# A change to a kernel

A Trainium2 kernel in raw Bass. Each change is traced through the code before it is run; then its result is given, and at the end why.

## The inputs

From the reference program:

~~~python
D_MODEL = 1024
BATCH = 1
SEQ = 256
DEPTH = 2
MEM_LEN = 256
EPS = 1e-6
Q_BLOCK = 128
A_HEADS = 8
A_QK_DIM = 64
A_V_DIM = 2 * A_QK_DIM
A_WIDTH = A_HEADS * A_V_DIM
B_WIDTH = D_MODEL // 2
CONV_W = 3
C_HEADS = 12
C_DIM = 128
C_WIDTH = C_HEADS * C_DIM
X_HEADS = 4
X_DIM = 128
X_WIDTH = X_HEADS * X_DIM
EVEN_MIX = A_WIDTH + B_WIDTH + X_WIDTH
ODD_MIX = C_WIDTH + X_WIDTH
EVEN_IN = 4 * A_WIDTH + 4 * B_WIDTH + 2 * X_WIDTH
ODD_IN = 4 * C_WIDTH + C_HEADS + 2 * X_WIDTH
DEPTH_2 = 1
GRID_W = 64
CTX_LEN = 256
HEAD_DIM = 64
ATTN_HEADS = 8
ATTN_KV_HEADS = 2
GQA_GROUP = ATTN_HEADS // ATTN_KV_HEADS
RET_HEADS = 8
ATTN_WIDTH = ATTN_HEADS * HEAD_DIM
KV_WIDTH = ATTN_KV_HEADS * HEAD_DIM
RET_WIDTH = RET_HEADS * HEAD_DIM
MIX_WIDTH = ATTN_WIDTH + RET_WIDTH
IN_PROJ_WIDTH = ATTN_WIDTH + 2 * KV_WIDTH + 4 * RET_WIDTH
FFN_HIDDEN = -(-8 * D_MODEL // (3 * 256)) * 256
N_MOD = 6
QBLOCK = 128
RET_CHUNK = 128
ROPE_BASE = 10000.0
ATTN_SCALE = HEAD_DIM ** -0.5
def setup_inputs(seed=0):
    out = dict(first_inputs(seed))
    for name, value in second_inputs(seed + 1).items():
        if name != "x":
            out[name + "_2"] = value
    return out
def setup_inputs(seed=0):
    import zlib
    import numpy as np
    out = dict(_drawn_inputs(seed))
    spreads = {}
    factors = {'e_norm_g': 3.112,
     'e_a_q_norm_g': 8.0,
     'e_a_k_norm_g': 8.0,
     'e_a_out_norm_g': 7.789,
     'e_b_conv_b': 8.0,
     'e_x_q_norm_g': 8.0,
     'e_x_k_norm_g': 8.0,
     'e_mem_norm_g': 8.0,
     'o_norm_g': 8.0,
     'o_c_q_norm_g': 8.0,
     'o_c_k_norm_g': 8.0,
     'o_x_q_norm_g': 8.0,
     'o_x_k_norm_g': 8.0,
     'o_mem_norm_g': 8.0,
     'g_post_mix_2': 200.0,
     'g_pre_ffn_2': 86.31,
     'g_post_ffn_2': 190.879,
     'q_norm_g_2': 64.0,
     'k_norm_g_2': 64.0,
     'ctx_2': 3.382,
     'c_ctx_2': 3.86,
     'b_mod_2': 8.0,
     'g_pre_mix_2': 8.0,
     'ret_decay_fwd_2': 8.0,
     'ret_decay_bwd_2': 8.0}
    for name, (base, spread) in spreads.items():
        noise = np.random.default_rng([zlib.crc32(name.encode()), seed]).standard_normal(out[name].shape)
        drawn = base * np.exp(spread * noise) if base else spread * noise
        out[name] = __import__('jax').numpy.asarray(drawn.astype(out[name].dtype))
    for name, factor in factors.items():
        out[name] = (out[name] * factor).astype(out[name].dtype)
    return out
~~~

## The kernel

This version passes the check below. Parts that the changes do not touch are left out, as marked.

~~~python
import math
from contextlib import ExitStack
import numpy as np
import concourse.bass as bass
from concourse import mybir
F32 = mybir.dt.float32
F32R = mybir.dt.float32r
ACT = mybir.ActivationFunctionType
ALU = mybir.AluOpType
AX = mybir.AxisListType
P = 128
D = 1024
T = 256
NT = T // P
KT = D // P
CW = 512
SUBK = 2
RAWK = 4
RAW_SLOTS, SPLIT_SLOTS, LEAD = 3, 4, 3
EPS = 1e-6
LAM_INIT = 0.8 - 0.6 * math.exp(-0.3 * 0)
FFN = 2816
EVEN_Y, ODD_Y, MIX_Y = 2048, 2048, 1024
BIG = -1e30
ROW = dict(e_norm=0, e_mem=8, o_norm=16, o_mem=24, pre_mix=32, pre_ffn=40, b_mod=48, c=96, c_ctx=104,
           conv_w=112, conv_b=124)
ROW2 = dict(aq=0, ak=1, aon=2, exq=3, exk=4, cq=5, ck=6, oxq=7, oxk=8)
CONST = {}
def constants():
# ... lines 30 to 39 left out
    at, out = 0, []
# ... lines 41 to 44 left out
    first = np.concatenate(out, axis=1)
# ... lines 46 to 55 left out
    return first, ret, np.ascontiguousarray(np.concatenate([cc, ss], axis=1))
class Step:
    def __init__(self, kind, panel=None, sub=None, h=None, src=None, dst=None, waits=(), xn=None, ready=None,
                 key=None, scale=None, bias=None, half=None, tile=None, gs=None, c=None, h_evac=None, gate=None,
# ... lines 60 to 66 stand in the diff
        self.tile, self.gs, self.c, self.h_evac, self.gate = tile, gs, c, h_evac, gate
        self.gate_tile, self.tiles, self.prev_s, self.part = gate_tile, tiles, prev_s, part
        self.what, self.after, self.rows, self.chunk, self.u, self.ctx = what, after, rows, chunk, u, ctx
        self.prev, self.mod_read, self.bias_done, self.which, self.mod_sb = prev, mod_read, bias_done, which, mod_sb
# ... lines 71 to 76 stand in the diff
class Sub:
    def __init__(self, i, panel, k0, nk, first, last, waits):
        self.i, self.panel, self.k0, self.nk, self.waits = i, panel, k0, nk, waits
        self.first, self.last = first, last
# ... lines 81 to 84 left out
    def __init__(self, type, g, j, tile, ready, gain=None, rows=None, part=0, base=0, kT_sb=None):
        self.type, self.g, self.j, self.tile, self.ready = type, g, j, tile, ready
# ... lines 87 to 90 left out
class Plan:
    def __init__(self):
        self.steps = []
        self.count = {}
        self.subs = []
        self.busy = {}
        self.acc_uses = 0
        self.src = {}
# ... lines 99 to 106 left out
    def tick(self, st, *names):
        for n in names:
            self.count[n] = self.count.get(n, 0) + 1
            st.on[n] = self.count[n]
    def step(self, kind, **kw):
        st = Step(kind, **kw)
        self.steps.append(st)
        return st
    def uses(self, st, bank, by):
        st.free[bank] = self.busy.get(bank)
        self.busy[bank] = (by, st.on[by])
    def next_acc(self, st, by):
        st.acc = self.acc_uses % 2
        st.free["acc"] = self.busy.get(("acc", st.acc))
        self.busy[("acc", st.acc)] = (by, st.on[by])
        self.acc_uses += 1
    def panel(self, w, col, ncols, src, evac, orient="tok", kts=KT, opened=False, order=None, put_off=False, **kw):
        pan = Panel(w, col, ncols, src, orient, kts)
        ev = Step("evac_" + evac, panel=pan, **kw)
# ... lines 126 to 132 stand in the diff
                 "mix": ("sq_ready", "sq_ready", "v_evac", "v_evac"), "ffa": ("tanh_ready", "gate_ready"), "ffb": ("ytmp_ready", "yhi_ready", "y_ready")}
        frees = {"norm": "qk_evac", "copy": "v_evac", "gate": "gate_ready", "conv_h": "v_evac", "conv_c": "conv_u",
                 "conv_b": "v_evac", "conv_z": "gate_ready", "resid": "resid_done", "forget": "forget_in",
                 "rope": "rope_done", "normrope": "norm_mid", "ctxkv": "v_evac", "latkv": "v_evac",
                 "mix": "v_evac", "ffa": "gate_ready", "ffb": "ytmp_ready"}
        pan.ev, pan.ticks, pan.frees = ev, ticks[evac], frees[evac]
        pan.acc = self.acc_uses % 2
        pan.free_acc = self.busy.get(("acc", pan.acc))
        self.acc_uses += 1
        pan.done = 0
        pan.put_off = put_off
        if not opened:
            for a, b in order or [(0, kts)]:
                self.parts(pan, a, b)
        return ev
    def parts(self, pan, first, end):
        for k0 in range(first, end, SUBK):
            nk = min(SUBK, end - k0)
            first = pan.done == 0
            pan.done += nk
            waits = []
# ... lines 154 to 160 stand in the diff
            self.subs.append(sub)
            self.steps.append(Step("sub", sub=sub))
            if sub.last:
                ev = pan.ev
                ev.done, ev.acc = len(self.subs), pan.acc
                self.tick(ev, *pan.ticks)
# ... lines 167 to 173 stand in the diff
                    self.put_off.append(ev)
                    if ev.kind == "evac_rope":
                        self.put_off.append(Step("late_half", first=ev))
# ... lines 177 to 188 left out
    def at(self, pos, make, rank=0):
        self.later.setdefault(max(pos, self.pos), []).append((rank, len(self.steps), make))
    def run_due(self, pos):
        for _, _, make in sorted(self.later.pop(pos, []), key=lambda x: x[0]):
            make()
# ... lines 194 to 212 stand in the diff
        self.heads += 1
        self.pending[h.g] = self.pending.get(h.g, 0) + 1
        kind = h.type
# ... lines 216 to 259 left out
        def due(at, make, rank=0):
# ... lines 261 to 327 left out
        for half in range(2):
            self.at(pos, lambda half=half: make(half))
    def residual(self):
        return [(n, self.count[n]) for n in ("resid_done", "post_done") if n in self.count]
    def load(self, what, after=0, rows=0):
        st = self.step("load", what=what, after=after, rows=rows)
        self.tick(st, "loaded_" + what)
        return st
    def mod(self, pos, chunk, ctx=False, gate=False):
# ... lines 337 to 343 left out
        def out():
# ... lines 345 to 348 left out
            st = self.step("mod_out", chunk=chunk, ctx=ctx, gate=gate, mod_read=self.count["mod_read"],
                           bias_done=self.count.get("bias_done", 0))
# ... lines 351 to 357 left out
def make_plan(stop=None):
    pl = Plan()
    def heads(kind, g, evs, base, n, tile0, gap=4, **kw):
        ready = [(s, e.on[s]) for e in evs for s in ("qk_evac", "v_evac") if s in e.on]
        for j in range(n):
            pl.head(Head(kind, g, j, tile0 + j, ready, **kw), base, gap)
# ... lines 364 to 378 stand in the diff
           pl.panel(W, 1536, CW, "x", "norm", gs=64, dst=("g1", 1)),
           pl.panel(W, 2560, CW, "x", "copy", dst=("g1", 2))]
# ... lines 381 to 385 left out
    evs = [pl.panel(W, 6144, CW, "x", "norm", gs=128, dst=("g0", 0)),
           pl.panel("e_w_mem_kv", 0, CW, "side", "norm", gs=128, dst=("g0", 1)),
           pl.panel("e_w_mem_kv", CW, CW, "side", "copy", dst=("g0", 2))]
# ... lines 389 to 395 stand in the diff
    pl.panel(W, 5120, CW, "x", "conv_b", "col")
    ev = pl.panel(W, 5632, CW, "x", "conv_z", "col", tile=8)
    st = pl.step("conv", gate=ev.on["gate_ready"], v_evac=pl.count["v_evac"])
# ... lines 399 to 414 stand in the diff
    pl.panel(W, 6144, 12, "x", "forget")
    pl.step("forget_log")
    def forget_sum():
        st = pl.step("forget_sum")
# ... lines 419 to 424 left out
    for g in range(3):
# ... lines 426 to 432 left out
        if g == 2:
            st = pl.norm_rows("g2", "g2", ("loaded_ctx", 16))
            pl.step("rope_tables")
# ... lines 436 to 443 stand in the diff
            pl.tick(s, "rows_in", "mask0", "mask1")
            masked["mask1"] = s.on["mask1"]
# ... lines 446 to 454 left out
    outs = [pl.panel("o_w_out", c * CW, CW, "y", "resid", kts=ODD_Y // P, c=c, opened=True) for c in range(2)]
# ... lines 456 to 458 left out
    if stop == 2:
        pl.flush()
# ... lines 461 to 470 stand in the diff
    v_evac = pl.count["v_evac"]
    def ctx_state():
        st = pl.step("ctx_state", v_evac=v_evac)
# ... lines 474 to 485 left out
        st = pl.step("gqa_kT", ready=[("rope_done", lat.on["rope_done"])])
# ... lines 487 to 498 left out
    outs = [pl.panel("w_out_2", c * CW, CW, "y", "mix", kts=MIX_Y // P, c=c, which=0, mod_sb=pl.count["mod_sb"],
# ... lines 500 to 505 left out
    ret_out()
    for o in outs:
# ... lines 508 to 522 stand in the diff
        slot = (j // CW) % 2
# ... lines 524 to 532 stand in the diff
def retention(pl, rq, pos):
    ready = [("rope_done", rq[1].on["rope_done"]), ("v_evac", rq[2].on["v_evac"])]
    turned, queries, scores, out = {}, {}, {}, {}
    def ret_q():
        st = pl.step("ret_q", rope_done=pl.count["rope_done"])
# ... lines 538 to 558 left out
        st = pl.step("ret_norm", half=half, ret_sb=pl.count["ret_sb"])
# ... lines 560 to 562 left out
        st = pl.step("ret_out", half=half, gate_ready=pl.gated[4])
# ... lines 564 to 580 left out
    for st in steps:
# ... lines 582 to 585 left out
        for n, kind, x in held:
# ... lines 587 to 602 left out
def finish(pl):
# ... lines 604 to 611 left out
    for st in pl.steps:
# ... lines 613 to 623 left out
    for st in out:
# ... lines 625 to 637 left out
            st.raw = mod_load
            st.raw.read = ("mod_read", st.on["mod_read"])
    pl.steps, pl.raws = out, raws
# ... lines 641 to 653 stand in the diff
    pl = make_plan(stop)
    ctx = ExitStack()
    with ctx:
# ... lines 657 to 666 left out
        xhi, xlo = (sb(n, [P, KT, T], F32R) for n in ("xhi", "xlo"))
        side_at = place[0]
        shi = sb("shi", [P, KT, T], F32R)
        slo_at = place[0]
        slo = sb("slo", [P, KT, T], F32R)
# ... lines 672 to 675 left out
        g2 = sb("g2", [P, 3072])
        zhi = sb("zhi", [P, 6, T], F32R, at=g2_at)
        zlo = sb("zlo", [P, 6, T], F32R, at=g2_at + 6 * T * 4)
        g0, g1 = sb("g0", [P, 3072]), sb("g1", [P, 3072])
        gates = sb("gates", [P, 16, T])
        h_res = sb("h_res", [P, NT, D])
# ... lines 682 to 685 left out
        scr = sb("scr", [P, 1024])
# ... lines 687 to 696 left out
        cols = sb("cols", [P, P + 9])
# ... lines 698 to 701 left out
        modc = sb("modc", [P, 2, 48])
        mcol = {n: sb("mc_" + n, [P, 8]) for n in ("mix_A", "ctx_A", "ffn_A")}
        small = sb("small", [P, 9, 16])
        half_neg = sb("half_neg", [P, 16])
        mixsq = sb("mixsq", [P, 2, NT])
# ... lines 707 to 724 left out
        rows_of = {"g0": g0[:, 0:2048].rearrange("p (t d) -> p t d", t=NT), "h": h_res[:, :, :],
                   "g2": g2[:, 0:2048].rearrange("p (t d) -> p t d", t=NT),
                   "gates": gflat[:, 0:2048].rearrange("p (t d) -> p t d", t=NT)}
# ... lines 728 to 744 left out
        acc = ctx.enter_context(nc.psum_tensor("acc", [P, 4, CW], F32))
# ... lines 746 to 748 left out
        S = {n: ctx.enter_context(nc.semaphore(n)) for n in SEMS}
        def acc2(a, n=CW):
            return acc[:, 2 * a:2 * a + 2, 0:n]
        def acct(a, n=4):
            return acc[:, 2 * a:2 * a + 2, :].rearrange("p b (c t) -> p (b c) t", t=T)[:, 0:n, :]
# ... lines 754 to 759 left out
        def y_part(k0, n, lo, p0=0, p1=P):
            t = ((yhi, zhi), (ylo, zlo))[lo][k0 >= 16]
            return t[p0:p1, k0 % 16:k0 % 16 + n, :]
        def scale_cols(key):
            if isinstance(key, int):
                return cols[:, key:key + 8]
            return {"mix_A": mcol["mix_A"][:, :], "ctx_A": mcol["ctx_A"][:, :], "ffn_A": mcol["ffn_A"][:, :],
                    "mix_B": modc[:, 0, 0:8], "ctx_B": modc[:, 1, 0:8], "ffn_B": modc[:, 0, 24:32]}[key]
# ... lines 768 to 773 left out
        def _(sp):
            for t in range(NT):
                sp.dma_start(rows_of["g0"][:, t, :], w["x"][0, t * P:(t + 1) * P, :]).then_inc(S[f"loaded_x{t}"], 16)
            for r in pl.raws:
# ... lines 778 to 780 left out
                src = w[r.w][r.row:r.row + r.nk * P, r.col:r.col + r.ncols].rearrange("(k p) n -> p k n", p=P)
# ... lines 782 to 791 left out
        def _(pe):
            mm, tr = nc.tensor.matmul, nc.tensor.transpose
            def wait(pair):
                if pair:
                    pe.wait_ge(S[pair[0]], pair[1])
            def sub(st):
                s, pan = st.sub, st.sub.panel
# ... lines 799 to 803 left out
                if pan.orient == "tok":
                    for t in range(NT):
                        o = acc[:, 2 * pan.acc + t, 0:pan.ncols]
                        for k in range(s.nk):
                            hi, lo = operand(pan.src, s.k0 + k)
                            a, z = s.first and k == 0, s.last and k == s.nk - 1
                            hi, lo = hi[:, t * P:(t + 1) * P], lo[:, t * P:(t + 1) * P]
# ... lines 811 to 813 left out
                else:
                    for c in range(pan.ncols // P):
                        o = acct(pan.acc)[:, c, :]
                        for k in range(s.nk):
                            hi, lo = operand(pan.src, s.k0 + k)
# ... lines 819 to 824 left out
            def setup(st):
                pe.wait_ge(S["loaded_rows"], 16 * 3)
                tr(tp[:, 0:P], rows1, ident)
# ... lines 828 to 838 stand in the diff
                h = st.h
                wait(st.free["tp"])
                for pair in h.ready:
                    wait(pair)
# ... lines 843 to 848 left out
            def scores(st):
                h = st.h
                pe.wait_ge(S["qkT_sb"], st.qkT_sb)
                for b in h.banks:
                    wait(st.free[b])
# ... lines 854 to 1033 left out
        def _(act):
# ... lines 1035 to 1043 left out
            def wait(pair):
                if pair and pair[1] > 0:
                    act.wait_ge(S[pair[0]], pair[1])
            def link(ins):
                chain[0] += 1
                ins.then_inc(S["act_chain"], 1)
                act.wait_ge(S["act_chain"], chain[0])
            def raises(ins, st, name):
                ins.then_inc(S[name], 1)
            def stat(st, i):
                return small[:, 3 * (st.on["rstd_ready"] % 3) + i, :]
            def before_squares(st):
                wait(("ms_ready", st.on["ms_ready"] - 1))
                wait(st.free["scr"])
            def squares(st, parts):
                for t, x in enumerate(parts):
                    ins = f(scr[:, 0:x.shape[1]], x, ACT.Square, accum_out=stat(st, 0)[:, t:t + 1])
                    if t + 1 < len(parts):
                        link(ins)
                ins.then_inc(S["sq_ready"], 1)
            def setup_gains(st):
                act.wait_ge(S["lam_in"], 1)
                f(small[:, 2, 14:16], small[:, 2, 12:14], ACT.Exp).then_inc(S["lam_exp"], 1)
                act.wait_ge(S["cols_sb"], 1)
                f(scol[:, :], cols[:, ROW["c"]:ROW["c"] + 16], ACT.Tanh, scale=0.5).then_inc(S["tanh_c"], 1)
                act.wait_ge(S["gains_ready"], 1)
            def split(st):
                s = st.sub
                raw_wait(act, s.raw)
                if s.i >= SPLIT_SLOTS:
                    act.wait_ge(S["sub_done"], s.i - SPLIT_SLOTS + 1)
                n = s.panel.ncols
# ... lines 1076 to 1102 stand in the diff
                f(scr[:, :].rearrange("p (t n) -> p t n", t=NT), acc2(st.acc), ACT.Square).then_inc(S["sq_ready"], 1)
            def evac_copy(st):
                act.wait_ge(S["sub_done"], st.done)
                if st.dst == ("g2", 2):
                    wait(("cum_out", 16))
                nc.scalar.copy(grp(*st.dst).rearrange("p (t n) -> p t n", t=NT), acc2(st.acc)).then_inc(S["v_evac"], 1)
            def evac_gate(st):
                act.wait_ge(S["sub_done"], st.done)
                n = st.panel.ncols // P
                f(gates[:, st.tile:st.tile + n, :], acct(st.acc, n), ACT.Tanh, scale=0.5).then_inc(S["tanh_ready"], 1)
            def evac_conv_h(st):
                act.wait_ge(S["sub_done"], st.done)
                nc.scalar.copy(g2[:, 0:1024].rearrange("p (c t) -> p c t", t=T), acct(st.acc)).then_inc(S["v_evac"], 1)
            def evac_conv_b(st):
                act.wait_ge(S["sub_done"], st.done)
# ... lines 1118 to 1239 left out
            def evac_mix(st):
                act.wait_ge(S["sub_done"], st.done)
                wait(st.free["scr"])
                f(scr[:, 0:CW], acc2(st.acc)[:, 0, :], ACT.Square, accum_out=mixsq[:, st.c, 0:1])\
                    .then_inc(S["sq_ready"], 1)
                wait(("v_evac", st.on["v_evac"] - 1))
                wait(("sq_ready", st.on["sq_ready"] - 1))
                f(scr[:, 0:CW], acc2(st.acc)[:, 1, :], ACT.Square, accum_out=mixsq[:, st.c, 1:2])\
                    .then_inc(S["sq_ready"], 1)
            def evac_ffb(st):
# ... lines 1250 to 1253 left out
            does = {"setup_gains": setup_gains, "split": split, "rows_norm": rows_norm, "rows_T": rows_T,
                    "evac_norm": evac_norm, "evac_normrope": evac_norm, "evac_copy": evac_copy, "evac_gate": evac_gate,
                    "evac_conv_z": evac_gate, "evac_ffa": evac_gate, "evac_conv_h": evac_conv_h,
                    "evac_conv_b": evac_conv_b, "conv": conv, "forget_log": forget_log, "forget_sum": forget_sum, "qkT": qkT_,
# ... lines 1258 to 1264 stand in the diff
        @block.vector
        def _(dve):
            tt, ts, stt = nc.vector.tensor_tensor, nc.vector.tensor_scalar, nc.vector.scalar_tensor_tensor
            chain = [0]
            def wait(pair):
                if pair and pair[1] > 0:
                    dve.wait_ge(S[pair[0]], pair[1])
            def link(ins):
                chain[0] += 1
                ins.then_inc(S["dve_chain"], 1)
                dve.wait_ge(S["dve_chain"], chain[0])
            def stat(st, i):
                return small[:, 3 * (st.on["rstd_ready"] % 3) + i, :]
# ... lines 1278 to 1280 left out
            def mean_rstd(st, n, size):
                mean(st, n, size)
                wait(("rstd_ready", st.on["rstd_ready"]))
# ... lines 1284 to 1287 left out
                nc.vector.tensor_copy(cols[:, :], tp[:, 0:P + 9]).then_inc(S["cols_sb"], 1)
            def setup_gains(st):
# ... lines 1290 to 1293 left out
                nc.vector.tensor_reduce(small[:, 2, 12:14], prod, AX.X, ALU.add).then_inc(S["lam_in"], 1)
# ... lines 1295 to 1301 left out
                dve.wait_ge(S["lam_exp"], 1)
                stt(neglam[:, :], small[:, 2, 15:16], -LAM_INIT, small[:, 2, 14:15], ALU.add, ALU.subtract)
                dve.wait_ge(S["tanh_c"], 1)
                link(stt(scol[:, :], scol[:, :], 1.0, cols[:, ROW["c"]:ROW["c"] + 16], ALU.add, ALU.mult))
                ts(scol[:, :], scol[:, :], 0.5, None, ALU.mult).then_inc(S["gains_ready"], 1)
                dve.wait_ge(S["gains_ready"], 1)
            def split(st):
                s, n = st.sub, st.sub.panel.ncols
                dve.wait_ge(S["hi_ready"], s.i + 1)
# ... lines 1311 to 1342 stand in the diff
                n, gs = 1024 // st.gs, st.gs
                wait(("sq_ready", st.on["sq_ready"]))
                link(nc.vector.tensor_reduce(stat(st, 0)[:, 0:n], heads_of(scr[:, :], n, gs), AX.X, ALU.add))
                mean(st, n, gs)
            def evac_norm_late(st):
                n, gs = 1024 // st.gs, st.gs
                wait(("rstd_ready", st.on["rstd_ready"]))
                tt(heads_of(grp(*st.dst), n, gs), acc2(st.acc).rearrange("p t (h d) -> p (t h) d", d=gs),
                   across(stat(st, 2)[:, 0:n], [P, n, gs]), ALU.mult).then_inc(S["qk_evac"], 1)
            def evac_gate(st):
                wait(("tanh_ready", st.on["tanh_ready"]))
                n = st.panel.ncols // P
                g = gates[:, st.tile:st.tile + n, :]
                stt(g, g, 1.0, acct(st.acc, n), ALU.add, ALU.mult).then_inc(S["gate_ready"], 1)
# ... lines 1357 to 1376 left out
            def conv(st):
                bb, y = (g2[:, a:a + 1024].rearrange("p (c t) -> p c t", t=T) for a in (1024, 2048))
                wait(("taps_done", 1))
                wait(("v_evac", st.v_evac))
                link(tt(y, y, bb, ALU.mult))
                wait(("gate_ready", st.gate))
                stt(y, y, 0.5, gates[:, 8:12, :], ALU.mult, ALU.mult).then_inc(S["ytmp_ready"], 1)
                wait(("yhi_ready", st.on["yhi_ready"]))
# ... lines 1385 to 1394 stand in the diff
                    .then_inc(S["forget_in"], 1)
            def forget_log(st):
                wait(("forget_in", 1))
                link(ts(fe[:, :, :], fx[:, :, :], -1.0, None, ALU.mult))
                tt(fe[:, :, :], fe[:, :, :], fx[:, :, :], ALU.min).then_inc(S["logf_a"], 1)
            def forget_sum(st):
                wait(("logf_e", 1))
                stt(logf[:, :, :], fx[:, :, :], 0.0, fe[:, :, :], ALU.min, ALU.subtract).then_inc(S["logf_ready"], 1)
# ... lines 1403 to 1496 left out
            def mod(st):
                raw_wait(dve, st.raw)
                half = RAWK // 2
                for k in range(st.part * half, st.part * half + half):
                    for v in range(2 if st.ctx else 1):
                        c = scol[:, 8 * v + RAWK * st.u + k:8 * v + RAWK * st.u + k + 1]
                        src = raw[:, st.raw.i % RAW_SLOTS, k, :]
                        if st.u == 0 and k == 0:
                            ins = ts(macc[:, v, :], src, c, None, ALU.mult)
                        else:
                            ins = stt(macc[:, v, :], src, c, macc[:, v, :], ALU.mult, ALU.add)
# ... lines 1508 to 1512 left out
            def mod_bias(st):
                wait(("bias_in", 16 * st.on["bias_in"]))
                tt(macc[0:1, 0, :], macc[0:1, 0, :], macc[0:1, 1, :], ALU.add).then_inc(S["bias_done"], 1)
            def mod_out(st):
                wait(("mod_ps", st.on["mod_ps"]))
                c = st.chunk
                if st.gate:
                    which = c >= 6
                    dve.wait_ge(S["loaded_post_ffn" if which else "loaded_post_mix"], 16)
                    g = post_gain[which][:, (c % 2) * CW:(c % 2 + 1) * CW]
                    tt(g, tp[:, :], g, ALU.mult).then_inc(S["mod_sb"], 1)
                    return
                for v in range(2 if st.ctx else 1):
                    last = tt(modc[:, v, 4 * c:4 * c + 4], opsum[:, 4 * v:4 * v + 4],
                              cols[:, ROW["b_mod"] + 4 * c:ROW["b_mod"] + 4 * c + 4], ALU.add)
                last.then_inc(S["mod_sb"], 1)
            def mod_cols(st):
# ... lines 1530 to 1537 stand in the diff
                for i, n in enumerate(("q", "k")):
                    g = growb[:, 64 * i:64 * i + 64]
                    def rep(a):
# ... lines 1541 to 1544 left out
            def evac_kv(st):
                ctx_side = st.kind == "evac_ctxkv"
                wait(("sq_ready", st.on["sq_ready"]))
                link(nc.vector.tensor_reduce(stat(st, 0)[:, 0:4], heads_of(scr[:, 0:256], 4, 64), AX.X, ALU.add))
                mean_rstd(st, 4, 64)
                tmp = scr[:, 256:512].rearrange("p (t h d) -> p t h d", t=NT, h=2)
# ... lines 1551 to 1554 left out
                dst = (ctx_k if ctx_side else lat_k).rearrange("p t (h d) -> p t h d", h=2)
# ... lines 1556 to 1647 left out
            def ret_norm(st):
# ... lines 1649 to 1659 left out
                tt(r, r, each(stat(st, 2)[:, 0:8]), ALU.mult).then_inc(S["rn_ready"], 1)
            def ret_out(st):
                wait(("rt_ps", st.on["rt_ps"]))
                z = scr[:, 0:512].rearrange("p (k t) -> p k t", t=T)
                wait(("gate_ready", st.gate_ready))
# ... lines 1665 to 1669 left out
            def evac_mix(st):
                dve.wait_ge(S["sub_done"], st.done)
                wait(("mod_sb", st.mod_sb))
                c = slice(st.c * CW, (st.c + 1) * CW)
                tt(mixed[:, 1, c], acc2(st.acc)[:, 1, :], post_gain[st.which][:, c], ALU.mult).then_inc(S["v_evac"], 1)
# ... lines 1675 to 1683 stand in the diff
                        ALU.mult, ALU.add).then_inc(S["post_done"], 1)
            def evac_ffb(st):
                dve.wait_ge(S["sub_done"], st.done)
                wait(st.free["scr"])
                n = len(st.tiles)
                z = scr[:, 0:n * T].rearrange("p (k t) -> p k t", t=T)
                wait(("gate_ready", st.gate))
# ... lines 1691 to 1712 left out
            def wait(pair):
                if pair and pair[1] > 0:
                    pool.wait_ge(S[pair[0]], pair[1])
# ... lines 1716 to 1801 left out
    named.update(const_first=first_c, const_ret=ret_c, const_rope=rope_c)
# ... lines 1803 to 1811 left out
~~~

## The check

Each version is built for the chip and then run in the instruction-level simulator with its race detector on. The run must end, and the outputs must be finite and agree with the reference within bounds. A version can fail by a data race, a semaphore race, a deadlock, NaN or inf, wrong values, a read of memory that it has not written, or a refusal by the build. The simulator fills memory that was never written with NaN and refuses most reads of bytes that still belong to an earlier tile.

## Change 1, to the kernel above

~~~diff
--- before.py
+++ after.py
@@ -60,7 +60,7 @@
                  gate_tile=None, tiles=None, prev_s=None, part=None, what=None, after=0, rows=0, chunk=None,
                  u=None, ctx=None, prev=None, mod_read=None, bias_done=None, which=None, mod_sb=None,
                  v_evac=None, g=None, rope_done=None, qfb=None, prev_o=None, qkT_sb=None, m_ready=None,
-                 am_ready=None, ret_sb=None, gate_ready=None, first=None, sq_ready=None):
+                 am_ready=None, ret_sb=None, gate_ready=None, first=None, sq_ready=None, both=False, summed=None, q=0):
         self.kind, self.on, self.free = kind, {}, {}
         self.panel, self.sub, self.h, self.src, self.dst, self.waits = panel, sub, h, src, dst, waits
         self.xn, self.ready, self.key, self.scale, self.bias, self.half = xn, ready, key, scale, bias, half
@@ -71,6 +71,7 @@
         self.v_evac, self.g, self.rope_done, self.qfb, self.prev_o = v_evac, g, rope_done, qfb, prev_o
         self.qkT_sb, self.m_ready, self.am_ready, self.ret_sb = qkT_sb, m_ready, am_ready, ret_sb
         self.gate_ready, self.first, self.sq_ready = gate_ready, first, sq_ready
+        self.both, self.summed, self.q = both, summed, q
 class Panel:
     def __init__(self, w, col, ncols, src, orient, kts):
         self.w, self.col, self.ncols, self.src, self.orient, self.kts = w, col, ncols, src, orient, kts
@@ -126,7 +127,7 @@
         ticks = {"norm": ("sq_ready", "ms_ready", "rstd_ready", "qk_evac"), "copy": ("v_evac",),
                  "gate": ("tanh_ready", "gate_ready"), "conv_h": ("v_evac",), "conv_c": ("conv_u",),
                  "conv_b": ("v_evac",), "conv_z": ("tanh_ready", "gate_ready"),
-                 "resid": ("resid_done",), "forget": ("forget_in",),
+                 "resid": ("resid_done", "resid_done", "sq_ready", "sq_ready"), "forget": ("forget_in",),
                  "rope": ("rope_done",), "normrope": ("sq_ready", "ms_ready", "rstd_ready", "norm_mid", "rope_done"),
                  "ctxkv": ("sq_ready", "ms_ready", "rstd_ready", "norm_mid", "v_evac", "rope_done"),
                  "latkv": ("sq_ready", "ms_ready", "rstd_ready", "norm_mid", "v_evac", "rope_done"),
@@ -154,7 +155,7 @@
             if first:
                 waits += [pan.free_acc] if pan.free_acc else []
             if pan.src in self.src:
-                waits.append(("rt_lo", self.src[pan.src] - (k0 < 4)))
+                waits.append(("rt_lo", self.src[pan.src] - 3 + k0 // 2))
             if pan.src == "y":
                 waits.append(("y_ready", max(self.tile_ready[k] for k in range(k0, k0 + nk))))
             sub = Sub(len(self.subs), pan, k0, nk, first, pan.done == pan.kts, waits)
@@ -167,7 +168,7 @@
                 self.busy[("acc", pan.acc)] = (pan.frees, ev.on[pan.frees])
                 scr_by = {"evac_norm": "ms_ready", "evac_rope": "rope_done", "evac_normrope": "rope_done",
                           "evac_ctxkv": "rope_done", "evac_latkv": "rope_done", "evac_ffb": "y_ready",
-                          "evac_mix": "sq_ready"}.get(ev.kind)
+                          "evac_mix": "sq_ready", "evac_resid": "sq_ready"}.get(ev.kind)
                 if scr_by:
                     self.uses(ev, "scr", scr_by)
                 if pan.put_off:
@@ -194,19 +195,31 @@
     def flush(self):
         while self.later:
             self.run_due(min(self.later))
-    def norm_rows(self, src, dst, *waits):
-        st = self.step("rows_norm", src=src, dst=dst, waits=waits)
-        self.tick(st, "sq_ready", "ms_ready", "rstd_ready", "rows_ready")
-        self.uses(st, "scr", "sq_ready")
+    def norm_rows(self, src, dst, *waits, both=False, summed=None):
+        st = self.step("rows_norm", src=src, dst=dst, waits=waits, both=both, summed=summed)
+        if summed is None:
+            self.tick(st, "sq_ready")
+        self.tick(st, "ms_ready", "rstd_ready", "rows_ready")
+        if both:
+            self.tick(st, "rows_ready", "rows_act", "rows_act")
+        if summed is None:
+            self.uses(st, "scr", "sq_ready")
         return st
-    def transposed(self, xn, ready, key, scale, bias=None):
-        for half in range(2):
-            st = self.step("rows_T", xn=xn, ready=ready, key=key, scale=scale, bias=bias, half=half)
+    def transposed(self, norm, key, scale, bias=None):
+        for q in range(4):
+            ready = [(n, norm.on[n] - 1 + q // 2 if norm.both else norm.on[n])
+                     for n in ("rows_ready", "rows_act") if n in norm.on]
+            st = self.step("rows_T", xn=norm.dst, ready=ready, key=key, scale=scale, bias=bias, q=q)
             self.tick(st, "rt_ps", "rt_hi", "rt_lo")
             if bias is not None:
-                self.tick(st, "rt_tmp")
                 self.uses(st, "scr", "rt_lo")
-            self.next_acc(st, "rt_tmp" if bias is not None else "rt_lo")
+                st.ready_cols = self.count["mcol_done"]
+            if q % 2 == 0:
+                self.next_acc(st, "rt_lo")
+                acc = st.acc
+            else:
+                st.acc, st.free["acc"] = acc, None
+                self.busy[("acc", acc)] = ("rt_lo", st.on["rt_lo"])
         self.src[key] = st.on["rt_lo"]
     def head(self, h, pos, gap=4):
         h.n = self.heads
@@ -364,15 +377,15 @@
             base += gap
         return base
     pl.step("setup")
-    st = pl.norm_rows("g0", "g0", ("loaded_x0", 16), ("loaded_x1", 16))
-    pl.transposed("g0", st.on["rows_ready"], "x", ROW["e_norm"])
+    st = pl.norm_rows("g0", "g0", ("loaded_x0", 16), ("loaded_x1", 16), both=True)
+    pl.transposed(st, "x", ROW["e_norm"])
     pl.step("setup_gains")
     W = "e_w_in"
     evs = [pl.panel(W, 0, CW, "x", "norm", gs=64, dst=("g0", 0))]
     stm = pl.norm_rows("h", "h", ("loaded_h", 16))
     evs += [pl.panel(W, 1024, CW, "x", "norm", gs=64, dst=("g0", 1)),
             pl.panel(W, 2048, CW, "x", "copy", dst=("g0", 2))]
-    pl.transposed("h", stm.on["rows_ready"], "side", ROW["e_mem"])
+    pl.transposed(stm, "side", ROW["e_mem"])
     b = heads("A", "g0", evs, pl.pos, 4, 0)
     pl.panel(W, 3072, CW, "x", "gate", "col", tile=0)
     evs = [pl.panel(W, 512, CW, "x", "norm", gs=64, dst=("g1", 0)),
@@ -389,7 +402,7 @@
     b = heads("X", "g0", evs, max(b, pl.pos), 4, 12, gain="ex")
     pl.panel(W, 6656, CW, "x", "gate", "col", tile=12)
     ch = pl.panel(W, 4096, CW, "x", "conv_h", "col")
-    pl.transposed("h", stm.on["rows_ready"], "side", ROW["o_mem"])
+    pl.transposed(stm, "side", ROW["o_mem"])
     pl.load("x", rows=pl.count["rt_ps"])
     pl.panel(W, 4608, CW, "x", "conv_c", "col", h_evac=ch.on["v_evac"])
     pl.step("conv_taps")
@@ -399,16 +412,16 @@
     pl.tick(st, "ytmp_ready", "yhi_ready", "y_ready")
     for k in range(8, 12):
         pl.tile_ready[k] = st.on["y_ready"]
-    for c in range(2):
-        pl.panel("e_w_out", c * CW, CW, "y", "resid", kts=EVEN_Y // P, c=c, order=[(0, 8), (12, 16), (8, 12)])
+    outs = [pl.panel("e_w_out", c * CW, CW, "y", "resid", kts=EVEN_Y // P, c=c, order=[(0, 8), (12, 16), (8, 12)])
+            for c in range(2)]
     assert not any(pl.pending.values())
     if stop == 1:
         pl.flush()
         pl.step("store")
         return finish(pl)
-    st = pl.norm_rows("h", "gates", *pl.residual())
+    st = pl.norm_rows("h", "gates", both=True, summed=outs)
     evs = [pl.panel("o_w_mem_kv", CW, CW, "side", "copy", dst=("g1", 2))]
-    pl.transposed("gates", st.on["rows_ready"], "x", ROW["o_norm"])
+    pl.transposed(st, "x", ROW["o_norm"])
     evs.append(pl.panel("o_w_mem_kv", 0, CW, "side", "norm", gs=128, dst=("g1", 1)))
     pl.tile_ready = {}
     W = "o_w_in"
@@ -436,8 +449,8 @@
         evs.append(pl.panel(W, 3072 + CW * g, CW, "x", "copy", dst=(buf, 2)))
         if g == 2:
             assert set(range(4)) <= set(pl.chunks)
-            pl.step("mod_cols", which="mix", mod_sb=pl.count["mod_sb"])
-            pl.transposed("g2", st.on["rows_ready"], "side", "ctx_A", "ctx_B")
+            pl.tick(pl.step("mod_cols", which="mix", mod_sb=pl.count["mod_sb"]), "mcol_done")
+            pl.transposed(st, "side", "ctx_A", "ctx_B")
         masked = {}
         def make_rows(g=g, masked=masked):
             s = pl.step("forget_rows", g=g, prev=pl.count.get("s_rd", 0))
@@ -461,10 +474,10 @@
         pl.step("store")
         return finish(pl)
     pl.load("ret", after=pl.count["o_ps"])
-    st = pl.norm_rows("h", "gates", *pl.residual())
+    st = pl.norm_rows("h", "gates", both=True, summed=[o.panel.ev for o in outs])
     pl.step("decays")
     pl.panel(V, 1280, CW, "side", "copy", dst=("g2", 0))
-    pl.transposed("gates", st.on["rows_ready"], "x", "mix_A", "mix_B")
+    pl.transposed(st, "x", "mix_A", "mix_B")
     pl.tile_ready = {}
     q = pl.panel(V, 0, CW, "x", "normrope")
     pl.panel(V, 1792, CW, "side", "copy", dst=("g2", 1))
@@ -508,15 +521,15 @@
         pl.parts(o.panel, 6, 8)
     assert set(pl.chunks) == set(range(10))
     pl.tile_ready = {}
-    st = pl.step("post", sq_ready=pl.count["sq_ready"], v_evac=pl.count["v_evac"])
+    st = pl.step("post", summed=outs, v_evac=pl.count["v_evac"])
     pl.tick(st, "ms_ready", "rstd_ready", "post_done", "post_done")
     if stop == 3:
         pl.step("store")
         return finish(pl)
     pl.load("post_ffn", after=pl.count["o_ps"])
-    st = pl.norm_rows("h", "gates", *pl.residual())
-    pl.step("mod_cols", which="ffn", mod_sb=pl.count["mod_sb"])
-    pl.transposed("gates", st.on["rows_ready"], "x", "ffn_A", "ffn_B")
+    st = pl.norm_rows("h", "gates", *pl.residual(), both=True)
+    pl.tick(pl.step("mod_cols", which="ffn", mod_sb=pl.count["mod_sb"]), "mcol_done")
+    pl.transposed(st, "x", "ffn_A", "ffn_B")
     pl.mod(pl.mod(pl.pos + 8, 10, gate=True), 11, gate=True)
     for j in range(0, FFN, CW):
         n = min(CW, FFN - j)
@@ -524,9 +537,10 @@
         a = pl.panel("w_ffn_in", j, n, "x", "ffa", "col", tile=4 * slot)
         pl.panel("w_ffn_in", FFN + j, n, "x", "ffb", "col", gate_tile=4 * slot, gate=a.on["gate_ready"],
                  tiles=list(range(j // P, (j + n) // P)))
+    outs = []
     for c in range(2):
-        pl.panel("w_ffn_out", c * CW, CW, "y", "mix", kts=FFN // P, c=c, which=1, mod_sb=pl.count["mod_sb"])
-    st = pl.step("post", sq_ready=pl.count["sq_ready"], v_evac=pl.count["v_evac"])
+        outs.append(pl.panel("w_ffn_out", c * CW, CW, "y", "mix", kts=FFN // P, c=c, which=1, mod_sb=pl.count["mod_sb"]))
+    st = pl.step("post", summed=outs, v_evac=pl.count["v_evac"])
     pl.tick(st, "ms_ready", "rstd_ready", "post_done", "post_done")
     pl.step("store")
     return finish(pl)
@@ -641,13 +655,13 @@
     return pl
 SEMS = """raw_loaded0 raw_loaded1 raw_loaded2 loaded_rows loaded_first loaded_x0 loaded_x1 loaded_h loaded_x loaded_ctx loaded_rope
 loaded_ret loaded_post_mix loaded_post_ffn hi_ready lo_ready sub_done mod_read mod_ps mod_sb
-sq_ready ms_ready rstd_ready rows_ready rt_ps rt_hi rt_lo rt_tmp qk_evac v_evac tanh_ready gate_ready
+sq_ready ms_ready rstd_ready rows_ready rows_act rt_ps rt_hi rt_lo qk_evac v_evac tanh_ready gate_ready
 conv_u resid_done forget_in rope_done norm_mid ytmp_ready yhi_ready y_ready
 qkT_ps qkT_sb s_ps s_rd mx_ready exp_ready p_ready PT_ps PT_sb o_ps on_ready oT_ps
 logf_ready logf_e cum_ps cum_sb cum_sb2 cum_out rows_in mask0 mask1
 gq_ps gq_sb gs_ps g_max g_exp g_p gPT_ps gPT_sb go_ps
 kfb_ready state_ps state_sb kT_ps kT_sb qfb_ready m_arg m_exp m_ready am_ready ret_sb ret_mid rn_ready
-post_done cols_ps cols_sb gains_ready lam_in lam_exp tanh_c lg_exp dec_arg dec_exp setup_pool bias_in bias_done logf_a
+post_done mcol_done cols_ps cols_sb gains_ready lam_in lam_exp tanh_c lg_exp dec_arg dec_exp setup_pool bias_in bias_done logf_a
 taps_done dve_chain act_chain pool_chain stored""".split()
 def program(nc, w, out, stop=None):
     first_c, ret_c, rope_c = constants()
@@ -828,11 +842,12 @@
                 mm(tp[:, P:P + 9], rows2, ident[0:9, 0:9], is_transpose=True).then_inc(S["cols_ps"], 1)
             def rows_T(st):
                 wait(st.free["acc"])
-                pe.wait_ge(S["rows_ready"], st.ready)
-                for k in range(4):
+                for pair in st.ready:
+                    wait(pair)
+                for k in range(2):
                     for t in range(NT):
-                        kk = 4 * st.half + k
-                        last = tr(acct(st.acc)[:, k, t * P:(t + 1) * P],
+                        kk = 2 * st.q + k
+                        last = tr(acct(st.acc)[:, kk % 4, t * P:(t + 1) * P],
                                   rows_of[st.xn][:, t, kk * P:(kk + 1) * P], ident)
                 last.then_inc(S["rt_ps"], 1)
             def qkT_(st):
@@ -1076,27 +1091,45 @@
                 nc.scalar.copy(whi[:, s.i % SPLIT_SLOTS, 0:s.nk, 0:n],
                                raw[:, s.raw.i % RAW_SLOTS, s.koff:s.koff + s.nk, 0:n]).then_inc(S["hi_ready"], 1)
             def rows_norm(st):
-                before_squares(st)
+                if st.summed is None:
+                    before_squares(st)
+                    for t in range(NT):
+                        for name, value in st.waits:
+                            if name != f"loaded_x{1 - t}":
+                                wait((name, value - (name == "post_done" and t == 0)))
+                        ins = f(scr[:, :], rows_of[st.src][:, t, :], ACT.Square, accum_out=stat(st, 0)[:, t:t + 1])
+                        if t == 0:
+                            link(ins)
+                    ins.then_inc(S["sq_ready"], 1)
+                if st.both:
+                    wait(("rstd_ready", st.on["rstd_ready"]))
+                    for c in (slice(0, CW), slice(CW, D)):
+                        f(rows_of[st.dst][:, 1, c], rows_of[st.src][:, 1, c], ACT.Copy, scale=stat(st, 2)[:, 1:2])\
+                            .then_inc(S["rows_act"], 1)
+            def rows_T(st):
+                hi = (xhi if st.key == "x" else shi)[:, 2 * st.q:2 * st.q + 2, :]
+                wait(("rt_ps", st.on["rt_ps"]))
+                a = scale_cols(st.scale)
+                b = None
+                if st.bias is not None:
+                    wait(("mcol_done", st.ready_cols))
+                    b = scale_cols(st.bias)
+                for k in range(2):
+                    kk = 2 * st.q + k
+                    if b is None:
+                        last = f(hi[:, k, :], acct(st.acc)[:, kk % 4, :], ACT.Copy, scale=a[:, kk:kk + 1])
+                    else:
+                        last = f(hi[:, k, :], acct(st.acc)[:, kk % 4, :], ACT.Identity, scale=a[:, kk:kk + 1],
+                                 bias=b[:, kk:kk + 1])
+                last.then_inc(S["rt_hi"], 1)
+            def evac_resid(st):
+                wait(st.free["scr"])
                 for t in range(NT):
-                    for name, value in st.waits:
-                        if name != f"loaded_x{1 - t}":
-                            wait((name, value - (name == "post_done" and t == 0)))
-                    ins = f(scr[:, :], rows_of[st.src][:, t, :], ACT.Square, accum_out=stat(st, 0)[:, t:t + 1])
-                    if t == 0:
-                        link(ins)
-                ins.then_inc(S["sq_ready"], 1)
-            def rows_T(st):
-                hi = (xhi if st.key == "x" else shi)[:, 4 * st.half:4 * st.half + 4, :]
-                if st.bias is None:
-                    wait(("rt_ps", st.on["rt_ps"]))
-                    c = scale_cols(st.scale)
-                    for k in range(4):
-                        last = f(hi[:, k, :], acct(st.acc)[:, k, :], ACT.Copy,
-                                 scale=c[:, 4 * st.half + k:4 * st.half + k + 1])
-                else:
-                    wait(("rt_tmp", st.on["rt_tmp"]))
-                    last = nc.scalar.copy(hi, scr[:, :].rearrange("p (k t) -> p k t", t=T))
-                last.then_inc(S["rt_hi"], 1)
+                    wait(("resid_done", st.on["resid_done"] - 1 + t))
+                    if t == 1:
+                        wait(("sq_ready", st.on["sq_ready"] - 1))
+                    f(scr[:, 0:CW], h_res[:, t, st.c * CW:(st.c + 1) * CW], ACT.Square,
+                      accum_out=mixsq[:, st.c, t:t + 1]).then_inc(S["sq_ready"], 1)
             def evac_norm(st):
                 act.wait_ge(S["sub_done"], st.done)
                 before_squares(st)
@@ -1258,7 +1291,7 @@
                     "late_exp": late_exp, "g_q": g_q, "g_exps": g_exps, "g_PT": g_PT, "g_pv": g_pv, "PT": PT, "pv": pv, "oT": oT, "decays": decays, "ctx_state": ctx_state,
                     "evac_ctxkv": evac_kv, "evac_latkv": evac_kv, "gqa_kT": gqa_kT, "ret_T": ret_T,
                     "ret_T2": ret_T2, "ret_decay": ret_decay, "ret_pv": ret_pv, "ret_norm": ret_norm, "ret_out": ret_out,
-                    "evac_mix": evac_mix, "evac_ffb": evac_ffb}
+                    "evac_mix": evac_mix, "evac_resid": evac_resid, "evac_ffb": evac_ffb}
             for st in pl.steps:
                 if st.kind in does:
                     does[st.kind](st)
@@ -1311,32 +1344,46 @@
                 slot = s.i % SPLIT_SLOTS
                 tt(wlo[:, slot, 0:s.nk, 0:n], raw[:, s.raw.i % RAW_SLOTS, s.koff:s.koff + s.nk, 0:n],
                    whi[:, slot, 0:s.nk, 0:n].bitcast(F32), ALU.subtract).then_inc(S["lo_ready"], 1)
+            def panels_rstd(st, done):
+                wait(("sq_ready", done[0].on["sq_ready"]))
+                link(ts(stat(st, 0)[:, 0:NT], mixsq[:, 0, :], 1.0 / D, EPS, ALU.mult, ALU.add))
+                wait(("sq_ready", done[1].on["sq_ready"]))
+                stt(stat(st, 1)[:, 0:NT], mixsq[:, 1, :], 1.0 / D, stat(st, 0)[:, 0:NT], ALU.mult, ALU.add)\
+                    .then_inc(S["ms_ready"], 1)
+                wait(("rstd_ready", st.on["rstd_ready"]))
             def rows_norm(st):
-                wait(("sq_ready", st.on["sq_ready"]))
-                mean_rstd(st, NT, D)
+                if st.summed is None:
+                    wait(("sq_ready", st.on["sq_ready"]))
+                    mean_rstd(st, NT, D)
+                else:
+                    panels_rstd(st, st.summed)
+                dst, src = rows_of[st.dst], rows_of[st.src]
+                if st.both:
+                    for c in (slice(0, CW), slice(CW, D)):
+                        ts(dst[:, 0, c], src[:, 0, c], stat(st, 2)[:, 0:1], None, ALU.mult).then_inc(S["rows_ready"], 1)
+                    return
                 for t in range(NT):
-                    last = ts(rows_of[st.dst][:, t, :], rows_of[st.src][:, t, :], stat(st, 2)[:, t:t + 1], None,
-                              ALU.mult)
+                    last = ts(dst[:, t, :], src[:, t, :], stat(st, 2)[:, t:t + 1], None, ALU.mult)
                 last.then_inc(S["rows_ready"], 1)
             def rows_T(st):
-                k0 = 4 * st.half
-                hi, lo = (t[:, k0:k0 + 4, :] for t in ((xhi, xlo) if st.key == "x" else (shi, slo)))
+                k0 = 2 * st.q
+                hi, lo = (t[:, k0:k0 + 2, :] for t in ((xhi, xlo) if st.key == "x" else (shi, slo)))
                 a = scale_cols(st.scale)
                 if st.bias is None:
                     wait(("rt_hi", st.on["rt_hi"]))
-                    for k in range(4):
-                        last = stt(lo[:, k, :], acct(st.acc)[:, k, :], a[:, k0 + k:k0 + k + 1],
+                    for k in range(2):
+                        last = stt(lo[:, k, :], acct(st.acc)[:, (k0 + k) % 4, :], a[:, k0 + k:k0 + k + 1],
                                    hi[:, k, :].bitcast(F32), ALU.mult, ALU.subtract)
                     last.then_inc(S["rt_lo"], 1)
                     return
                 b = scale_cols(st.bias)
-                tmp = scr[:, :].rearrange("p (k t) -> p k t", t=T)
+                tmp = scr[:, st.q % 2 * CW:st.q % 2 * CW + CW].rearrange("p (k t) -> p k t", t=T)
                 wait(("rt_ps", st.on["rt_ps"]))
                 wait(st.free["scr"])
-                for k in range(4):
-                    last = ts(tmp[:, k, :], acct(st.acc)[:, k, :], a[:, k0 + k:k0 + k + 1],
+                for k in range(2):
+                    last = ts(tmp[:, k, :], acct(st.acc)[:, (k0 + k) % 4, :], a[:, k0 + k:k0 + k + 1],
                               b[:, k0 + k:k0 + k + 1], ALU.mult, ALU.add)
-                last.then_inc(S["rt_tmp"], 1)
+                link(last)
                 wait(("rt_hi", st.on["rt_hi"]))
                 tt(lo, tmp, hi.bitcast(F32), ALU.subtract).then_inc(S["rt_lo"], 1)
             def evac_norm(st):
@@ -1385,10 +1432,11 @@
                 tt(ylo[:, 8:12, :], y, yhi[:, 8:12, :].bitcast(F32), ALU.subtract).then_inc(S["y_ready"], 1)
             def evac_resid(st):
                 dve.wait_ge(S["sub_done"], st.done)
-                if st.on["resid_done"] == 1:
+                if st.on["resid_done"] == 2:
                     dve.wait_ge(S["loaded_x"], 16)
-                r = h_res[:, :, st.c * CW:(st.c + 1) * CW]
-                tt(r, acc2(st.acc), r, ALU.add).then_inc(S["resid_done"], 1)
+                for t in range(NT):
+                    r = h_res[:, t, st.c * CW:(st.c + 1) * CW]
+                    tt(r, acc2(st.acc)[:, t, :], r, ALU.add).then_inc(S["resid_done"], 1)
             def evac_forget(st):
                 dve.wait_ge(S["sub_done"], st.done)
                 tt(fx[:, :, :], acc2(st.acc, 12), fbb[:, :].unsqueeze(1).to_broadcast([P, NT, 12]), ALU.add)\
@@ -1530,8 +1578,10 @@
                 wait(("mod_sb", st.mod_sb))
                 for name, v, at, g in ((("mix_A", 0, 8, "pre_mix"), ("ctx_A", 1, 8, "pre_mix"))
                                        if st.which == "mix" else (("ffn_A", 0, 32, "pre_ffn"),)):
-                    link(stt(mcol[name][:, :], modc[:, v, at:at + 8], 1.0, cols[:, ROW[g]:ROW[g] + 8],
-                             ALU.add, ALU.mult))
+                    last = stt(mcol[name][:, :], modc[:, v, at:at + 8], 1.0, cols[:, ROW[g]:ROW[g] + 8],
+                               ALU.add, ALU.mult)
+                last.then_inc(S["mcol_done"], 1)
+                wait(("mcol_done", st.on["mcol_done"]))
             def rope_tables(st):
                 dve.wait_ge(S["loaded_rope"], 16 * 3)
                 base = ropes["ret"]
@@ -1675,9 +1725,7 @@
                 wait(("sq_ready", st.on["sq_ready"] - 1))
                 tt(mixed[:, 0, c], acc2(st.acc)[:, 0, :], post_gain[st.which][:, c], ALU.mult).then_inc(S["v_evac"], 1)
             def post(st):
-                wait(("sq_ready", st.sq_ready))
-                link(tt(stat(st, 0)[:, 0:NT], mixsq[:, 0, :], mixsq[:, 1, :], ALU.add))
-                mean_rstd(st, NT, D)
+                panels_rstd(st, [x.panel.ev for x in st.summed])
                 wait(("v_evac", st.v_evac))
                 for t in range(NT):
                     stt(h_res[:, t, :], mixed[:, t, :], stat(st, 2)[:, t:t + 1], h_res[:, t, :],
~~~

### Trace

1. The hunks, in order.
- `Step`: new fields `both`, `summed`, `q`.
- `ticks`: `resid` raises `resid_done` twice and `sq_ready` twice.
- `parts`: the `rt_lo` wait becomes `- 3 + k0 // 2`; `evac_resid` now uses `scr`, released by `sq_ready`.
- `norm_rows`, `transposed`: optional split between two engines, `rows_act`; quarters instead of halves, two quarters per `acc` pair.
- `make_plan`: `norm_rows` objects are passed on, `outs` kept, `mcol_done` ticked, `post` takes `summed`.
- `SEMS`: `rows_act` and `mcol_done` in, `rt_tmp` out.
- PE `rows_T`: two column tiles per step, at `kk % 4`.
- ACT: `rows_norm` writes row tile 1; `rows_T` reads PSUM in the bias case too; new `evac_resid` squares into `mixsq`.
- DVE: `panels_rstd`, split `rows_norm`, quartered `rows_T`, `evac_resid` per t, `mcol_done`, `post`.

2. `rt_lo` arithmetic. `transposed` ticks `rt_lo` four times; with the last value V, the quarters are V-3, V-2, V-1, V. SUBK is 2, so k0 = 0, 2, 4, 6 wait for V-3, V-2, V-1, V. Quarter q covers tiles 2q and 2q+1, exactly k0 and k0+1. DVE raises `rt_lo` after waiting for `rt_hi`, so both halves of the split are present. Closed.

3. Do the quarters overwrite xhi while PE still reads it? ACT writes hi only after `wait(("rt_ps", st.on["rt_ps"]))`, and the transpose that raises it sits behind all earlier matmuls. The Trainium skill's tensor-engine page says matmuls start and complete in program order. Closed.

4. Banks of the quarters. `acct` views two 2 KiB banks as four tiles of 256 fp32. q=0 uses `kk % 4` = 0, 1, which is bank 2a; q=1 uses 2, 3, which is bank 2a+1; q=2 takes the other pair; q=3 its second bank. For odd q, `st.free["acc"]` is None. Its bank was covered by the even quarter's waits, and PE writing 2a+1 while ACT or DVE reads 2a touches different banks. `busy` is then moved to the odd quarter's `rt_lo`. Closed.

5. Rows readiness. With `both`, `rows_ready` is ticked twice, to N, and `rows_act` twice, to M. q = 0, 1 wait for N-1 and M-1: columns 0 to 511 of row tiles 0 (DVE) and 1 (ACT). kk = 0..3 spans columns 0 to 511. q = 2, 3 wait for N and M. Without `both`, the full value is used and `rows_act` is not in `on`. Every name is in `SEMS`. Closed.

6. First norm in place in g0. ACT squares both row tiles before `sq_ready`; DVE waits for `sq_ready`, and both engines wait for `rstd_ready` before scaling. ACT writes row 1, DVE row 0. The statistic reaches ACT after the rstd semaphore. Closed.

7. `evac_resid`. The first panel has `on["resid_done"]` = 2, matching the changed `== 2` test for `loaded_x`. DVE raises 1 then 2; ACT waits for `on - 1 + t`, so 1 then 2. The second panel uses 3 and 4. ACT's second Square waits for `sq_ready - 1`, ordering the rewrite of `scr`; the first waits for `free["scr"]`. `acc` is released by the last `resid_done`, and ACT reads only h_res. Closed.

8. `panels_rstd`. It waits for panel 0's last `sq_ready` and reads `mixsq[:, 0, :]`, links, then panel 1's and reads `mixsq[:, 1, :]`. The result is s0/D + EPS + s1/D, the old mean plus EPS. The first `outs` holds the Steps that `panel` returns; the second caller takes `o.panel.ev`, the same Step. Can a later panel overwrite `mixsq` early? ACT waits for `rstd_ready` in a `both` norm before the next group, after DVE's reads. Closed.

9. `mcol_done`. The last `stt` carries the increment, DVE waits for it itself, and ACT waits for `st.ready_cols` before `scale_cols`. `count["mcol_done"]` exists before each bias `transposed`, because the tick line precedes it. `modc` is covered: `mod_cols` waits for `mod_sb`. Closed.

10. The bias path of `rows_T`, ctx quarter 0. Before, DVE alone read PSUM: it wrote `scr`, raised `rt_tmp`, and ACT copied `scr`. Now ACT runs `wait(("rt_ps", ...))`, `wait(("mcol_done", ...))` and then `f(hi[:, k, :], acct(st.acc)[:, kk % 4, :], ACT.Identity, ...)`. DVE runs `wait(("rt_ps", ...))`, `wait(st.free["scr"])` and then `ts(tmp[:, k, :], acct(st.acc)[:, (k0 + k) % 4, :], ...)`. Its `wait(("rt_hi", ...))` comes only after those two reads and `link(last)`.

Is anything ordering the two engines' reads? Both hang on the same `rt_ps`. DVE has passed `mcol_done` earlier. `free["scr"]` names an earlier use of `scr`; for q=1 it is q=0's `rt_lo`, which says nothing about q=1's ACT read. So ACT and DVE read tiles 0 and 1 of the same bank, all 128 partitions, with no wait between them, in each of four quarters.

11. Is a read beside a read a fault? The Trainium skill's PSUM page says it is: two engines in the same bank and quadrant at once raise `PSUM_COLLISION`, ScalarE read with VectorE read included, and colliding readers mostly get wrong data. The no-bias path keeps them apart: DVE reads PSUM only after `rt_hi`. `evac_mix` alternates the engines with `v_evac - 1` and `sq_ready - 1` between two pure reads of one bank, ordering needed only for the bank. `evac_gate` waits for `tanh_ready` likewise. The bias path is the one visible place without such a wait.

12. Do they meet in time? In the ctx case `mod_cols` immediately precedes the transposes on DVE, so both engines may reach their waits on `rt_ps` before PE raises it, and both are then released by one increment. In the FFN case the same follows `mod_cols`. Overlap is likely in at least one of the 12 bias quarters, and the order is missing on every schedule.

13. Remaining: values of the bias path. hi is the rounded `a*x+b` from ACT, tmp is DVE's `a*x+b`, and lo = tmp - hi restores tmp up to rounding. The `scr` halves alternate with q and `rt_lo` guards them. Per-partition scale and bias operands are legal on ACT's `Identity`. `finish` and the reordering of held steps are left out, so nothing is claimed from them.

14. Weighing. The counts, quarters, `mixsq` and `mcol_done` close. The one access left unordered is the concurrent ACT and DVE read of one PSUM bank in the bias branch of `rows_T`, met first at the context transposes. The forecast is a failure by a PSUM bank conflict; the remaining doubt is whether the check flags two reads.

Verdict before the run: it fails with a data race (chance of passing: 30 in 100).

### Result

The version failed with a data race.

~~~text
PsumBankConflict: PSUM bank conflict (core 0): DVE READ(acc) and the earlier Activation READ(acc) both use PSUM bank 0, partitions 0-31, and nothing orders them: the earlier instruction is Activation instruction #411 and engine DVE is only synchronized with Activation instructions through #409.
Prior Instruction I-7864 : ACT Activation out=[dt.float32r@shi_54_set+256:[[2048, 128], [1, 256]]] in=[dt.float32@acc_set+256:[[2048, 128], [1, 256]], dt.float32@modc_87_set+49:[[96, 128], [1, 1]], dt.float32@mc_ctx_A_89_set+1:[[8, 128], [1, 1]], 0] func=ActivationFunctionType.Identity  update:S[rt_hi]++1
Current Instruction I-9851 : DVE TensorScalarPtr wait:S[sq_ready]>=29 out=[dt.float32@scr_71_set:[[1024, 128], [1, 256]]] in=[dt.float32@acc_set:[[2048, 128], [1, 256]], dt.float32@mc_ctx_A_89_set:[[8, 128], [1, 1]], dt.float32@modc_87_set+48:[[96, 128], [1, 1]]] op0=AluOpType.mult reverse0=False op1=AluOpType.add reverse1=False apply_transpose=False is_tensor_scalar_addr=False is_scalar_tensor_tensor=False is_tensor_tensor_scan=False negate_second_output=False 
~~~

## Trying a fix

Step 10 found it. The ACT Identity reading `acc_set+256` (#411) and the DVE TensorScalarPtr reading `acc_set` are one quarter's bank 0 reads. DVE is synchronized only through #409. A repair must place `rt_hi` before DVE's PSUM reads, as the no-bias branch does.

~~~diff
--- before.py
+++ after.py
@@ -1379,5 +1379,5 @@
                 b = scale_cols(st.bias)
                 tmp = scr[:, st.q % 2 * CW:st.q % 2 * CW + CW].rearrange("p (k t) -> p k t", t=T)
-                wait(("rt_ps", st.on["rt_ps"]))
+                wait(("rt_hi", st.on["rt_hi"]))
                 wait(st.free["scr"])
                 for k in range(2):
@@ -1385,5 +1385,4 @@
                               b[:, k0 + k:k0 + k + 1], ALU.mult, ALU.add)
                 link(last)
-                wait(("rt_hi", st.on["rt_hi"]))
                 tt(lo, tmp, hi.bitcast(F32), ALU.subtract).then_inc(S["rt_lo"], 1)
             def evac_norm(st):
~~~

ACT raises `rt_hi` on its last PSUM read, after its own wait for `rt_ps`, so DVE's reads follow both PE's write and ACT's reads. ACT may run on to the next quarter, which lies in another bank. No count changes, and ACT waits only for the earlier `mcol_done`, so no cycle appears. The remaining doubt is a second fault later in the program, in the FFN norm or in left-out code. Chance of passing: 82 in 100.

The patched version passed the check.

The run confirms that one order, `rt_hi` before DVE's reads, closes the reported pair with no second fault; the patched version was not run on a chip. The patch cures the fault and gives up the overlap of the two engines' reads within a bias quarter. The forecast's "ACT waits only for the earlier `mcol_done`" is false: ACT also waits for `rt_ps`, and PE may wait for an earlier `rt_lo`, though neither closes a cycle. Its "must" is too strong: making ACT's reads wait for DVE's would also order the two.

## Why change 1 failed

The deciding rule stands in the message and in the Trainium skill's PSUM page: two engines may not access one bank and quadrant at once, reads included. Before the change, DVE alone read PSUM in this branch and raised `rt_tmp`; ACT then copied `scr`. The change has both engines read the bank after `rt_ps`, with no order between their reads.

On a chip the run would raise `PSUM_COLLISION`, and the values would mostly be wrong, whenever the reads overlap (not run).

The trace in hindsight. Step 10 decided it, and step 11 supplied the rule for two reads. The result settles the doubt of step 14: the check does flag two reads, and at the context transposes as forecast.

Step 12's timing remark about likely overlap was a guess, since `finish` is left out. The message needs only the missing order, which step 12 also states.

To carry over. When a change lets a second engine access a PSUM bank, check that the two engines' accesses to each bank and quadrant they share are ordered, even if both only read and touch different columns.
